# Hybrid trunk layer: pooled and state-space branches, gating, RMS-normalised output

A Trainium2 kernel in Tile, and a series of changes to it. Each change is traced through the code, then its result is given.

The kernel builds a list of steps, each a group of matmuls on the tensor engine with `pre` and `post` callbacks, and `emit` issues them in order under `tc.manual_schedule()`. In the steps, float32 operands are split into a high and a low `F32R` part, and three products are summed in PSUM. Weight chunks pass through three `raw` buffers, most activations through 32 `S` slots, and large buffers through two `Q` slots; `mm_p` and `aux_p` hold four PSUM banks each. Generators in `bg` are resumed by a clock of 2.56 per pass, so that side work runs between the steps. Tile orders the accesses to each tile, and, when all slots of its tag are taken, a new tile waits until an earlier tile of its tag is released.

## The inputs

The reference program's inputs, by name, type and shape:

~~~text
x: float32 [1, 1024, 2048]
p: float32 [1, 1, 1024, 256]
norm_gain: float32 [1, 2048]
w_in: float32 [1, 2048, 4096]
w_pool: float32 [1, 4, 256, 256]
pool_scale: float32 [1, 1024]
a_re: float32 [1, 64, 64]
a_im: float32 [1, 64, 64]
log_dt: float32 [1, 64]
b_re: float32 [1, 64, 64, 16]
b_im: float32 [1, 64, 64, 16]
c_re: float32 [1, 64, 16, 64]
c_im: float32 [1, 64, 16, 64]
d_skip: float32 [1, 1024]
w_glu: float32 [1, 1024, 2048]
w_out: float32 [1, 2048, 2048]
w_ple: float32 [1, 256, 2048]
w_ple_gate: float32 [1, 2048, 2048]
final_gain: float32 [2048]
~~~

## The kernel

This version passes the check below. Parts that the changes do not touch are left out, as marked.

~~~python
from contextlib import ExitStack
import concourse.bass as bass
import concourse.tile as tile
from concourse import mybir
from concourse._compat import with_exitstack
from concourse.masks import make_identity
F32 = mybir.dt.float32
F32R = mybir.dt.float32r
I32 = mybir.dt.int32
AF = mybir.ActivationFunctionType
ALU = mybir.AluOpType
PSUM = bass.MemoryType.PSUM
DRAM = bass.MemoryType.DRAM
P = 128
L = 1024
HT = 512
D = 2048
KD = D // P
W = 1024
KW = W // P
G = 64
N = 64
C = 16
T = 8
NC = L // T
EPS = 1e-6
A_RE_MAX = -1e-4
MAGIC = 12582912.0
NW = 6
@with_exitstack
def hybrid_trunk(ctx: ExitStack, tc: tile.TileContext, x, p, norm_gain, w_in, w_pool, pool_scale,
                 a_re, a_im, log_dt, b_re, b_im, c_re, c_im, d_skip, w_glu, w_out, w_ple,
                 w_ple_gate, final_gain, out):
    nc = tc.nc
    sp = nc.sync
    dve = nc.vector
    act = nc.scalar
    pool = nc.gpsimd
    pe = nc.tensor
    x = x[0]
    p = p[0, 0]
# ... lines 42 to 48 left out
    cst = ctx.enter_context(tc.tile_pool(name="cst", bufs=1))
    s_p = ctx.enter_context(tc.tile_pool(name="s_p", bufs=32))
    q_p = ctx.enter_context(tc.tile_pool(name="q_p", bufs=2))
    r_p = ctx.enter_context(tc.tile_pool(name="r_p", bufs=3))
    w_p = ctx.enter_context(tc.tile_pool(name="w_p", bufs=NW))
    st_p = ctx.enter_context(tc.tile_pool(name="st_p", bufs=11))
    mm_p = ctx.enter_context(tc.tile_pool(name="mm_p", bufs=4, space=PSUM))
    aux_p = ctx.enter_context(tc.tile_pool(name="aux_p", bufs=4, space=PSUM))
    dr = ctx.enter_context(tc.tile_pool(name="dr", bufs=1, space=DRAM))
    ctx.enter_context(tc.manual_schedule())
    xT_d = dr.tile([D, L], F32, name="xT_d")
    u_d = dr.tile([W, T, NC], F32, name="u_d")
    g_d = dr.tile([W, T, NC], F32, name="g_d")
    sg_d = dr.tile([W, L], F32, name="sg_d")
    pg_d = dr.tile([W, L], F32, name="pg_d")
    ya_d = dr.tile([W, L], F32, name="ya_d")
    h_d = dr.tile([D, L], F32, name="h_d")
    B_d = dr.tile([P, G, P], F32, name="B_d")
    L_d = dr.tile([P, G, P], F32, name="L_d")
    K_d = dr.tile([G * C * P + P], F32, name="K_d")
    def st(dt=F32, shape=(P, HT), name="st"):
        return st_p.tile(list(shape), dt, tag="st", name=name)
    def slot(name):
        return s_p.tile([P, 2, HT], F32R, tag="S", name=name)
    def aux(name="aux"):
        return aux_p.tile([P, HT], F32, tag="aux", name=name)
    def f(ap):
        return ap.bitcast(F32)
    def tt(eng, o, a, b, op):
        eng.tensor_tensor(out=o, in0=a, in1=b, op=op)
    def ts(eng, o, a, s1, op0, s2=None, op1=None):
        if op1 is None:
            eng.tensor_scalar(out=o, in0=a, scalar1=s1, scalar2=None, op0=op0)
        else:
            eng.tensor_scalar(out=o, in0=a, scalar1=s1, scalar2=s2, op0=op0, op1=op1)
    def stt(o, a, s, b, op0, op1):
        dve.scalar_tensor_tensor(out=o, in0=a, scalar=s, in1=b, op0=op0, op1=op1)
    par = st(name="par")[0:40, 0:P]
    sp.dma_start(out=par[0:16], in_=norm_gain[0].rearrange("(k p) -> k p", p=P))
    sp.dma_start(out=par[16:32], in_=final_gain.rearrange("(k p) -> k p", p=P))
    sp.dma_start(out=par[32:40], in_=pool_scale[0].rearrange("(k p) -> k p", p=P))
    ident = cst.tile([P, P], F32, name="ident")
    make_identity(nc, ident)
    ones = cst.tile([P, P], F32, name="ones")
    dve.memset(ones, 1.0)
    inv = cst.tile([P, 16], F32, name="inv")
    for i in range(16):
        pool.memset(inv[:, i:i + 1], 1.0 / (i + 1))
    sgn = cst.tile([P, 2], F32, name="sgn")
# ... lines 98 to 101 left out
    mhalf = cst.tile([P, 4], F32, name="mhalf")
    pool.memset(mhalf, -0.5)
    AR = cst.tile([P, 64], F32, name="AR")
    AI = cst.tile([P, 64], F32, name="AI")
    AR2 = cst.tile([P, 64], F32, name="AR2")
    AI2 = cst.tile([P, 64], F32, name="AI2")
    tA = cst.tile([P, 64], F32, name="tA")
    tB = cst.tile([P, 64], F32, name="tB")
    dT = cst.tile([16, G], F32, name="dT")
    parT = cst.tile([P, 40], F32, name="parT")
    mask = cst.tile([P, T], F32, name="mask")
    mk = st(name="mk")[0:T, 0:P]
    pool.memset(mk, 0.0)
    for i in range(T):
        pool.memset(mk.rearrange("p (c i) -> p c i", i=T)[0:T - i, :, i], 1.0)
    rstd = cst.tile([P, L], F32, tag="rs", name="rstd")
    ssq = cst.tile([P, 2, 4, 8], F32, name="ssq")
    rs4 = cst.tile([P, 2, 4], F32, name="rs4")
    chunks = []
    steps = []
    def chunk(ap, nk):
        chunks.append({"ap": ap, "nk": nk, "raw": None, "last": None})
        return len(chunks) - 1
    def step(ch, kk, mats, pre=(), post=()):
        chunks[ch]["last"] = len(steps)
        steps.append({"ch": ch, "kk": kk, "mats": mats, "pre": list(pre), "post": list(post),
                      "w": None, "nw": 1, "dur": 1.28 * len(mats)})
    def wide_step(ch, mats, post=()):
        if ch is not None:
            chunks[ch]["last"] = len(steps)
        steps.append({"ch": ch, "kk": None, "mats": mats, "pre": [], "post": list(post),
                      "w": None, "nw": 0 if ch is None else 2, "dur": 0.64 * len(mats)})
    acts = {}
    banks = {}
    bg = []
    clock = [0.0, 0.0]
    late = []
    def store(o, i, n=1):
        late.append([n, o, i])
    def emit_stores(every=False):
        for e in list(late):
            e[0] -= 1
            if e[0] < 0 or every:
                late.remove(e)
                sp.dma_start(out=e[1], in_=e[2])
    def load(c):
        ch = chunks[c]
        ch["raw"] = r_p.tile([P, 4, P], F32, tag="raw", name="raw")
        o = ch["raw"][:, 0:ch["nk"]]
        if len(ch["ap"].shape) == 2:
            o = o.rearrange("p a c -> p (a c)")
        sp.dma_start(out=o, in_=ch["ap"])
    def split(s):
        sd = steps[s]
        if sd["ch"] is None:
            return
        if sd["kk"] is None:
            raw = chunks[sd["ch"]]["raw"].rearrange("p a c -> p (a c)")
            sd["w"] = split_wide(raw)
            return
        raw = chunks[sd["ch"]]["raw"][:, sd["kk"]:sd["kk"] + 2]
        w = w_p.tile([P, 2, 2, P], F32R, tag="w", name="w")
        act.copy(out=w[:, 0], in_=raw)
        tt(dve, w[:, 1], raw, f(w[:, 0]), ALU.subtract)
        sd["w"] = w
    def split_wide(raw):
        hi, lo = (w_p.tile([P, 2, 2, P], F32R, tag="w", name="w").rearrange(
            "p a b c -> p (a b c)") for _ in range(2))
        act.copy(out=hi, in_=raw)
        tt(dve, lo, raw, f(hi), ALU.subtract)
        return hi, lo
    def run_mats(s):
        sd = steps[s]
        w = sd["w"]
        if sd["kk"] is None:
            for key, new, ak, cols, wk, start, stop in sd["mats"]:
                if start:
                    banks[key] = new()
                hi, lo = w or acts[wk]
                a = acts[ak]
                for j, (ai, b) in enumerate(((0, hi), (0, lo), (1, hi))):
                    pe.matmul(out=banks[key], lhsT=a[:, ai, cols], rhs=b, start=start and j == 0,
                              stop=stop and j == 2)
            return
        for key, ks, start, stop in sd["mats"]:
            if start:
                banks[key] = mm_p.tile([P, HT], F32, tag="mm", name="mm")
        for i in range(2):
            for j, (wi, ai) in enumerate(((0, 0), (0, 1), (1, 0))):
                for key, ks, start, stop in sd["mats"]:
                    a = acts[ks[i]]
                    pe.matmul(out=banks[key], lhsT=w[:, wi, i], rhs=a[:, ai],
                              start=start and i == 0 and j == 0, stop=stop and i == 1 and j == 2)
    SA = 4
    state = {"split": 0, "load": 0}
    def emit_loads():
        while state["load"] < len(chunks):
            c = state["load"]
            if c >= 3 and chunks[c - 3]["last"] >= state["split"]:
                return
            load(c)
            state["load"] += 1
    def emit(s):
        emit_loads()
        emit_stores()
        while (state["split"] <= min(s + SA, len(steps) - 1)
               and sum(d["nw"] for d in steps[s:state["split"] + 1]) <= NW):
            split(state["split"])
            state["split"] += 1
        sd = steps[s]
        for fn in sd["pre"]:
            fn()
        while clock[1] <= clock[0]:
            for g in list(bg):
                if next(g, "end") == "end":
                    bg.remove(g)
            clock[1] += 2.56
        run_mats(s)
        clock[0] += sd["dur"]
        for fn in sd["post"]:
            fn()
        sd["w"] = None
    def block(wap, ks, halves, akey, bkey, post):
        n = len(ks)
        for c0 in range(0, n, 4):
            nk = min(4, n - c0)
            ch = chunk(wap[:, c0:c0 + nk], nk)
            for kk in range(0, nk, 2):
                k = c0 + kk
                mats = [((bkey, h), [(akey(ks[k + i]), h) for i in range(2)], k == 0, k + 2 == n)
                        for h in halves]
                last = k + 2 == n
                step(ch, kk, mats, post=[(lambda h=h: post(h)) for h in halves] if last else ())
    xq = {}
    def x_load(h, j):
        if h and j < 6:
            xq[h, j] = s_p.tile([P, 4, 256], F32, tag="S", name="xs")
        else:
            if j % 4 == 0 or (h and j == 6):
                xq["t"] = q_p.tile([P, 4, 4, 256], F32, tag="Q", name="xq")
            xq[h, j] = xq["t"][:, j % 4]
        sp.dma_start(out=xq[h, j],
                     in_=x[h * HT:(h + 1) * HT, j * 256:(j + 1) * 256].rearrange(
                         "(t q) c -> q t c", q=P))
    def x_proc(h, j):
        xr = xq.pop((h, j))
        for d in range(2):
            k = 2 * j + d
            b = aux()
            for i in range(4):
                pe.transpose(b[:, i * P:(i + 1) * P], xr[:, i, d * P:(d + 1) * P], ident)
            xt = st(name="xt")
            act.copy(out=xt, in_=b)
            sl = slot("hn")
            acts[("hn", k), h] = sl
            ts(dve, sl[:, 0], xt, parT[:, k:k + 1], ALU.mult)
            stt(sl[:, 1], xt, parT[:, k:k + 1], f(sl[:, 0]), ALU.mult, ALU.subtract)
            store(xT_d[k * P:(k + 1) * P, h * HT:(h + 1) * HT], xt, 2)
        junk = st(name="junk")
        for i in range(4):
            act.activation(out=junk[:, 0:256], in_=xr[:, i], func=AF.Square,
                           accum_out=ssq[:, h, i, j:j + 1])
    def x_rstd_a(h):
        dve.tensor_reduce(out=rs4[:, h], in_=ssq[:, h], axis=mybir.AxisListType.X, op=ALU.add)
        ts(dve, rs4[:, h], rs4[:, h], 1.0 / D, ALU.mult, EPS, ALU.add)
        tt(pool, rs4[:, h], rs4[:, h], mhalf, ALU.pow)
    def x_rstd_d(h):
        dg = st(name="dg")
        for i in range(4):
            ts(dve, dg[:, i * P:(i + 1) * P], ident, rs4[:, h, i:i + 1], ALU.mult)
        xq["dg", h] = dg
    def x_rstd_b(h):
        b = aux()
        dg = xq.pop(("dg", h))
        for i in range(4):
            pe.matmul(out=b[:, i * P:(i + 1) * P], lhsT=ones, rhs=dg[:, i * P:(i + 1) * P],
                      start=True, stop=True)
        act.copy(out=rstd[:, h * HT:(h + 1) * HT], in_=b)
    def rs(h):
        return rstd[:, h * HT:(h + 1) * HT]
    def u_post(mb):
        def post(h):
            o = st(name="u")
            b = banks.pop((("u", mb), h))
            tt(dve, o.rearrange("p (t k) -> p k t", t=T), b.rearrange("p (k t) -> p k t", t=T),
               rs(h).rearrange("p (k t) -> p k t", t=T), ALU.mult)
            store(u_d[mb * P:(mb + 1) * P, :, h * 64:(h + 1) * 64],
                  o.rearrange("p (t k) -> p t k", t=T))
        return post
    def gate_post(nm, mb, dst):
        def post(h):
            a = st(name="ga")
            b = banks.pop(((nm, mb), h))
            tt(dve, a, b, rs(h), ALU.mult)
            s = st(name="gs")
            act.activation(out=s, in_=a, func=AF.Sigmoid)
            tt(pool if nm == "sg" else dve, s, s, a, ALU.mult)
            store(dst[mb * P:(mb + 1) * P, h * HT:(h + 1) * HT], s, 2)
        return post
    def hn_key(k):
        return ("hn", k)
    ALLK = list(range(KD))
    def in_cols(col):
        return w_in[:, :, col * P:(col + 1) * P]
    NH = 3
    for h in range(2):
        for c0 in range(0, KD, 4):
            chs = [chunk(in_cols(16 + mb)[:, c0:c0 + 4], 4) for mb in range(NH)]
            order = [(kk, mb) for kk in (0, 2) for mb in range(NH)]
            if c0 in (4, 8):
                order.sort(key=lambda a: a[1])
            for kk, mb in order:
                k = c0 + kk
                step(chs[mb], kk, [((("u", mb), h), [(("hn", k), h), (("hn", k + 1), h)],
                                    k == 0, k + 2 == KD)],
                     post=[lambda mb=mb, h=h: u_post(mb)(h)] if k + 2 == KD else ())
    for j in range(8):
        at = max(0, 3 * j - 4)
        steps[at]["pre"].append(lambda j=j: x_proc(0, j))
    for j in range(8):
        at = 3 * j + 3
        steps[at]["pre"].insert(0, lambda j=j: x_load(1, j))
        steps[at + 13]["pre"].append(lambda j=j: x_proc(1, j))
    steps[18]["pre"].append(lambda: x_rstd_a(0))
    steps[20]["pre"].append(lambda: x_rstd_d(0))
    steps[21]["pre"].append(lambda: x_rstd_b(0))
    steps[39]["pre"].append(lambda: x_rstd_a(1))
    steps[41]["pre"].append(lambda: x_rstd_d(1))
    steps[42]["pre"].append(lambda: x_rstd_b(1))
    for mb in range(NH, KW):
        block(in_cols(16 + mb), ALLK, (0, 1), hn_key, ("u", mb), u_post(mb))
    pr = {}
    def wait(n):
        for _ in range(n):
            yield
    def both(*gens):
        gens = list(gens)
        while gens:
            gens = [g for g in gens if next(g, "end") != "end"]
            yield
    def ss_prep():
        qa = q_p.tile([P, 4096], F32, tag="Q", name="qa")
        qb = q_p.tile([P, 4096], F32, tag="Q", name="qb")
        PR = qa[:, 0:576].rearrange("p (i g) -> p i g", i=9)
        PI = qa[:, 576:1152].rearrange("p (i g) -> p i g", i=9)
# ... lines 347 to 355 left out
        for j in range(2):
            sp.dma_start(out=nav[:, 0, j], in_=a_re[0])
            sp.dma_start(out=nav[:, 1, j], in_=a_im[0])
        sp.dma_start(out=na[0:64, 256:272], in_=d_skip[0].rearrange("(g c) -> g c", c=C))
        sp.dma_start(out=tmp[:, 0], in_=log_dt[0].partition_broadcast(P))
        nb = qb[0:64, 0:2048].rearrange("g (q c) -> g q c", c=C)
        for r, src in enumerate((b_re, b_im)):
            sp.dma_start(out=qb[0:64, r * 1024:(r + 1) * 1024],
                         in_=src[0].rearrange("g n c -> g (n c)"))
        yield
# ... lines 366 to 461 left out
        def bc(v):
            return v.unsqueeze(2).to_broadcast([P, G, C])
# ... lines 464 to 472 left out
    def bc4(v, g0):
        return v[:, g0:g0 + 4].unsqueeze(2).to_broadcast([P, 4, T, C])
    def pw(v, g0, i0):
        return v[:, i0:i0 + T, g0:g0 + 4].rearrange("p i g -> p g i").unsqueeze(3).to_broadcast(
            [P, 4, T, C])
# ... lines 478 to 563 left out
    V = {}
    def u_rows(dst, g0):
        sp.dma_start(out=dst.rearrange("p (g k) -> p g k", g=4),
                     in_=u_d.rearrange("(g c) t k -> (c t) g k", c=C)[:, g0:g0 + 4])
    def ss_v():
        for i in range(2):
            V[i] = q_p.tile([P, 64, 64], F32, tag="Q", name="V")
        tiles = {}
        def ld(g0):
            if g0 < G:
                bt = st(name="vb")
                ut = st(name="vu")
                sp.dma_start(out=bt.rearrange("p (g m) -> p g m", g=4), in_=B_d[:, g0:g0 + 4])
                u_rows(ut, g0)
                tiles[g0] = bt, ut
# ... lines 579 to 602 left out
    def cmul(eng, cur, prev, ar, ai, t1, t2):
        tt(eng, t1, prev, ar, ALU.mult)
        n = len(prev.shape)
        a, b = ("p (r c) -> p r c", 1) if n == 2 else ("p k (r c) -> p k r c", 2)
        sw = prev.rearrange(a, r=2)
        sw = sw[:, ::-1] if n == 2 else sw[:, :, ::-1]
        tt(eng, t2.rearrange(a, r=2), sw, ai.rearrange(a, r=2), ALU.mult)
        tt(eng, cur, cur, t1, ALU.add)
        tt(eng, cur, cur, t2, ALU.add)
    def bulk(eng, cur, prev):
        n = cur.shape[1]
        t1 = st(name="t1")[:, 0:n * 64].rearrange("p (k c) -> p k c", c=64)
        t2 = st(name="t2")[:, 0:n * 64].rearrange("p (k c) -> p k c", c=64)
        cmul(eng, cur, prev, AR.unsqueeze(1).to_broadcast([P, n, 64]),
             AI.unsqueeze(1).to_broadcast([P, n, 64]), t1, t2)
# ... lines 618 to 640 left out
    def ss_y():
        tiles = {}
        def ld(g0):
            if g0 >= G:
                return
            lt, ttl, ut, sv = (st(name=nm) for nm in ("yl", "yt", "yu", "ys"))
            sp.dma_start(out=lt.rearrange("p (g m) -> p g m", g=4), in_=L_d[:, g0:g0 + 4])
            kr = K_d[g0 * C * P:]
            sp.dma_start(out=ttl.rearrange("p (g m) -> p g m", g=4),
                         in_=bass.AP(tensor=kr.tensor, offset=kr.offset,
                                     ap=[[C, P], [C * P, 4], [1, P]]))
            u_rows(ut, g0)
            tiles[g0] = lt, ttl, ut, sv
        def mask_t(g0):
            lt, tr, ut, sv = tiles[g0]
            tm = st(name="ytm")
            tt(pool, tm.rearrange("p (g c i) -> p g i c", g=4, i=T),
               tr.rearrange("p (g i c) -> p g i c", g=4, i=T),
               mask.unsqueeze(1).unsqueeze(3).to_broadcast([P, 4, T, C]), ALU.mult)
            tiles[g0] = lt, tm, ut, sv
# ... lines 661 to 709 left out
    def ssm():
        yield from ss_prep()
        yield from both(ss_b(), ss_l())
        yield
        yield from ss_v()
        yield from ss_scan()
        yield from ss_y()
# ... lines 717 to 722 left out
    def pool_start(gi):
        pw_t["f", gi] = q_p.tile([P, 4, L], F32, tag="Q", name="pf")
    def v_post(mb):
        def post(h):
            if ("f", mb // 2) not in pw_t:
                pool_start(mb // 2)
            b = banks.pop((("pi", mb), h))
            v = pw_t["f", mb // 2][:, mb % 2, h * HT:(h + 1) * HT]
            tt(dve, v, b, rs(h), ALU.mult)
        return post
    def pool_win(gi, m):
# ... lines 734 to 752 left out
        if m == 0:
            pw_t["r", gi] = q_p.tile([P, 2, 2, L], F32R, tag="Q", name="pd")
# ... lines 755 to 762 left out
    def pg_load(mb):
        for h in range(2):
            pgt[mb, h] = st(name="pgt")
            sp.dma_start(out=pgt[mb, h], in_=pg_d[mb * P:(mb + 1) * P, h * HT:(h + 1) * HT])
    def ya_post(mb):
        def post(h):
            b = banks.pop((("pm", mb), h))
            g = pgt.pop((mb, h))
            stt(g, b, parT[:, 32 + mb:33 + mb], g, ALU.mult, ALU.mult)
            store(ya_d[mb * P:(mb + 1) * P, h * HT:(h + 1) * HT], g)
        return post
    def in_block(mb, halves=(0, 1)):
        block(in_cols(mb), ALLK, halves, hn_key, ("pi", mb), v_post(mb))
        if 1 in halves:
            steps[-1]["post"].append(lambda: bg.append(pool_win(mb // 2, mb % 2)))
    def pool_mm(gi):
        for m in range(2):
            mb = 2 * gi + m
            s0 = len(steps)
            wv = w_pool[gi].rearrange("(k q) c -> q k c", q=P)[:, :, m * P:(m + 1) * P]
            block(wv, [2 * gi, 2 * gi + 1], (0, 1), lambda k: ("pd", k), ("pm", mb), ya_post(mb))
            steps[s0 - 1]["pre"].append(lambda mb=mb: pg_load(mb))
    in_block(6)
    in_block(7)
# ... lines 787 to 794 left out
    pool_mm(0)
    i_last0 = len(steps)
    in_block(2, (1,))
    in_block(3, (1,))
    i_last1 = len(steps)
    ygt = {}
    def gT_load(ct, h):
        t = st(name="gt")
        sp.dma_start(out=t.rearrange("p (t k) -> p t k", t=T),
                     in_=g_d[ct * P:(ct + 1) * P, :, h * 64:(h + 1) * 64])
        ygt[ct, h] = t
    def gT_split(ct, h):
        t = ygt.pop((ct, h)).rearrange("p (t k) -> p t k", t=T)[:, ::-1]
        sl = slot("g")
        acts[("g", ct), h] = sl
        hi = sl[:, 0].rearrange("p (k t) -> p t k", t=T)
        lo = sl[:, 1].rearrange("p (k t) -> p t k", t=T)
        act.copy(out=hi, in_=t)
        tt(dve, lo, t, f(hi), ALU.subtract)
    def glu_post_b(j):
        def post(h):
            b = banks.pop((("gb", j), h))
            s = st(name="sb")
            act.activation(out=s, in_=b, func=AF.Sigmoid)
            tt(pool, s, s, ygt.pop(("sg", j, h)), ALU.mult)
            ygt["s", j, h] = s
        return post
    def glu_post_a(j):
        def post(h):
            a = banks.pop((("ga", j), h))
            s = ygt.pop(("s", j, h))
            tt(dve, s, a, s, ALU.mult)
            sl = slot("yb")
            acts[("yb", j), h] = sl
            act.copy(out=sl[:, 0], in_=s)
            tt(dve, sl[:, 1], s, f(sl[:, 0]), ALU.subtract)
        return post
    def sg_load(j, h):
        ygt["sg", j, h] = st(name="sgt")
        sp.dma_start(out=ygt["sg", j, h], in_=sg_d[j * P:(j + 1) * P, h * HT:(h + 1) * HT])
    GK = list(range(KW))
    def glu(j, halves):
        s0 = len(steps)
        block(w_glu[:, :, W + j * P:W + (j + 1) * P], GK, halves, lambda k: ("g", k), ("gb", j),
              glu_post_b(j))
        block(w_glu[:, :, j * P:(j + 1) * P], GK, halves, lambda k: ("g", k), ("ga", j),
              glu_post_a(j))
        for h in halves:
            steps[s0]["pre"].append(lambda h=h: sg_load(j, h))
    i_glu = len(steps)
    glu(0, (0,))
    glu(1, (0,))
    pool_mm(1)
    i_glu1 = len(steps)
    glu(0, (1,))
    glu(1, (1,))
    i_glu2 = len(steps)
    for j in range(2, KW):
        glu(j, (0, 1))
    for i in range(2 * KW):
        at = i_last0 - 8 + 3 * i // 2
        steps[at]["pre"].append(lambda i=i: gT_load(i % KW, i // KW))
        steps[max(at + 3, i_last0 + i)]["pre"].append(lambda i=i: gT_split(i % KW, i // KW))
    yat = {}
    def ya_load(ct, h):
        yat[ct, h] = st(name="yat")
        sp.dma_start(out=yat[ct, h], in_=ya_d[ct * P:(ct + 1) * P, h * HT:(h + 1) * HT])
    def ya_split(ct, h):
        t = yat.pop((ct, h))
        if h == 0:
            if ct % 4 == 0:
                yat["q", ct // 4] = q_p.tile([P, 4, 2, HT], F32R, tag="Q", name="yaq")
            sl = yat["q", ct // 4][:, ct % 4]
        else:
            sl = slot("ya")
        acts[("ya", ct), h] = sl
        act.copy(out=sl[:, 0], in_=t)
        tt(dve, sl[:, 1], t, f(sl[:, 0]), ALU.subtract)
    for ct in range(KW):
        steps[i_glu2 + 8 + 2 * ct]["pre"].append(lambda ct=ct: ya_load(ct, 0))
        steps[i_glu2 + 10 + 2 * ct]["pre"].append(lambda ct=ct: ya_split(ct, 0))
    xtl = {}
    def xt_load(mb, h):
        xtl[mb, h] = st(name="xtl")
        sp.dma_start(out=xtl[mb, h], in_=xT_d[mb * P:(mb + 1) * P, h * HT:(h + 1) * HT])
    def h_post(mb):
        def post(h):
            b = banks.pop((("h", mb), h))
            t = xtl.pop((mb, h))
            tt(dve, t, b, t, ALU.add)
            store(h_d[mb * P:(mb + 1) * P, h * HT:(h + 1) * HT], t)
        return post
    YK = [("ya", k) for k in range(KW)] + [("yb", k) for k in range(KW)]
    def o_block(mb, halves):
        block(w_out[:, :, mb * P:(mb + 1) * P], YK, halves, lambda k: k, ("h", mb), h_post(mb))
        for h in halves:
            steps[-3]["pre"].append(lambda h=h: xt_load(mb, h))
# ... lines 892 to 906 left out
    def h_load(k, h):
        hl[k, h] = st(name="hl")
        sp.dma_start(out=hl[k, h], in_=h_d[k * P:(k + 1) * P, h * HT:(h + 1) * HT])
    def h_split(k, h):
        t = hl.pop((k, h))
        sl = slot("h")
        acts[("h", k), h] = sl
        act.copy(out=sl[:, 0], in_=t)
        tt(dve, sl[:, 1], t, f(sl[:, 0]), ALU.subtract)
    def p_load(k, h):
        hl["p", k, h] = st(name="pl")
        sp.dma_start(out=hl["p", k, h].rearrange("q (t c) -> q t c", t=4),
                     in_=p[h * HT:(h + 1) * HT, k * P:(k + 1) * P].rearrange(
                         "(t q) c -> q t c", q=P))
    def p_proc(k, h):
        t = hl.pop(("p", k, h))
        b = aux()
        for i in range(4):
            pe.transpose(b[:, i * P:(i + 1) * P], t[:, i * P:(i + 1) * P], ident)
        sl = slot("p")
        acts[("p", k), h] = sl
        act.copy(out=sl[:, 0], in_=b)
        tt(dve, sl[:, 1], b, f(sl[:, 0]), ALU.subtract)
    fin = {}
    o4 = cst.tile([P, 2, 4], F32, name="o4")
    CG = 4
    GW = D // CG
    def fg_load():
        t = cst.tile([P, L], F32, tag="rs", name="fg")
        sp.dma_start(out=t, in_=final_gain[0:L].partition_broadcast(P))
        fin["fg"] = [t[:, 0:GW], t[:, GW:]] + [st(name="fg") for _ in range(2)]
        for i in range(2):
            sp.dma_start(out=fin["fg"][2 + i],
                         in_=final_gain[L + i * GW:L + (i + 1) * GW].partition_broadcast(P))
    def nat(h, tb):
        return fin["nat", h][tb // 2][:, tb % 2]
    def hs_pre(k, h):
        hs = st(name="hs")
        a = acts[("h", k), h]
        tt(pool, hs, f(a[:, 0]), f(a[:, 1]), ALU.add)
        fin["hs", k, h] = hs
    def back(k, h):
        if k == 0:
            fin["nat", h] = [q_p.tile([P, 2, D], F32, tag="Q", name="nat") for _ in range(2)]
        hs = fin.pop(("hs", k, h))
        if k % 4 == 0:
            fin["b"] = [aux("bk") for _ in range(4)]
        for tb in range(4):
            pe.transpose(fin["b"][tb][:, (k % 4) * P:(k % 4 + 1) * P],
                         hs[:, tb * P:(tb + 1) * P], ident)
    def back_copy(cg, h):
        for tb in range(4):
            o = nat(h, tb)[:, cg * GW:(cg + 1) * GW]
            if tb % 2:
                dve.tensor_copy(out=o, in_=fin["b"][tb])
            else:
                act.copy(out=o, in_=fin["b"][tb])
        del fin["b"]
    def sig(cg, h, tb):
        s = fin["s", tb] = st(name="sig")
        act.activation(out=s, in_=banks.pop(("dg", cg, h, tb)), func=AF.Sigmoid)
    def join(cg, h, tb):
        s = fin["s", tb]
        tt(dve, s, banks.pop(("dp", cg, h, tb)), s, ALU.mult)
        o = nat(h, tb)[:, cg * GW:(cg + 1) * GW]
        tt(dve, o, s, o, ALU.add)
    def squares(cg, h, tb):
        o = nat(h, tb)[:, cg * GW:(cg + 1) * GW]
        act.activation(out=fin.pop(("s", tb)), in_=o, func=AF.Square,
                       accum_out=ssq[:, h, tb, cg:cg + 1])
        if not (h and cg == CG - 1):
            tt(pool, o, o, fin["fg"][cg], ALU.mult)
    def norm(h, tb):
        r = o4[:, h, tb:tb + 1]
        dve.tensor_reduce(out=r, in_=ssq[:, h, tb, 0:CG], axis=mybir.AxisListType.X, op=ALU.add)
        ts(dve, r, r, 1.0 / D, ALU.mult, EPS, ALU.add)
        tt(pool, r, r, mhalf[:, 0:1], ALU.pow)
        return r
    def final(h):
        for tb in range(4):
            r = norm(h, tb)
            for j in range(2):
                o = nat(h, tb)[:, j * 1024:(j + 1) * 1024]
                if j:
                    act.activation(out=o, in_=o, func=AF.Identity, scale=r)
                else:
                    ts(dve, o, o, r, ALU.mult)
            store(out[h * HT + tb * P:h * HT + (tb + 1) * P], nat(h, tb))
            yield
    def last(tb):
        h, n = 1, nat(1, tb)
        r = norm(h, tb)
        o = n[:, 3 * GW:]
        stt(o, o, r, fin["fg"][3], ALU.mult, ALU.mult)
        act.activation(out=n[:, 0:1024], in_=n[:, 0:1024], func=AF.Identity, scale=r)
        o = n[:, 2 * GW:3 * GW]
        ts(dve, o, o, r, ALU.mult)
        for j in range(2):
            sp.dma_start(out=out[HT + tb * P:HT + (tb + 1) * P, j * 1024:(j + 1) * 1024],
                         in_=n[:, j * 1024:(j + 1) * 1024])
    def wide(cg, h):
        return w_ple_gate[:, :, cg * GW:(cg + 1) * GW]
    def tok(tb):
        return slice(tb * P, (tb + 1) * P)
    def mm():
        return mm_p.tile([P, HT], F32, tag="mm", name="mm")
    def embed(cg, h):
        for k in range(2):
            wide_step(chunk(w_ple[:, k, cg * GW:(cg + 1) * GW], 4),
                      [(("dp", cg, h, tb), aux, (("p", k), h), tok(tb), None, k == 0, k == 1)
                       for tb in range(4)])
    for h in range(2):
        for cg in range(CG):
            s0 = len(steps)
            if h and cg == CG - 1:
                break
            for k in range(KD):
                wide_step(chunk(w_ple_gate[:, k, cg * GW:(cg + 1) * GW], 4),
                          [(("dg", cg, h, tb), mm, (("h", k), h), tok(tb), None, k == 0,
                            k == KD - 1) for tb in range(4)],
                          post=[lambda tb=tb, cg=cg, h=h: sig(cg, h, tb) for tb in range(4)]
                          if k == KD - 1 else ())
            embed(cg, h)
            steps[-1]["post"].extend([lambda tb=tb, cg=cg, h=h: join(cg, h, tb)
                                      for tb in range(4)])
            at = s0 + (9 if h and cg == 0 else 2)
            for i in range(4):
                k = 4 * cg + i
                steps[at + i]["pre"].append(lambda k=k, h=h: hs_pre(k, h))
                steps[at + i + 1]["pre"].append(lambda k=k, h=h: back(k, h))
            steps[at + 5]["pre"].append(lambda cg=cg, h=h: back_copy(cg, h))
    i_e = len(steps)
    cg = CG - 1
    for tb in range(4):
        for c0 in range(0, KD, 4):
            wide_step(None, [(("dg", cg, 1, tb), mm, (("h", c0 + i), 1), tok(tb), ("wl", c0 + i),
                              c0 + i == 0, c0 + i == KD - 1) for i in range(4)],
                      post=[lambda tb=tb: sig(cg, 1, tb), lambda tb=tb: join(cg, 1, tb), lambda tb=tb: squares(cg, 1, tb),
                            lambda tb=tb: last(tb)][:4 if tb else 1] if c0 == 12 else ())
        if tb == 0:
            embed(cg, 1)
            steps[-1]["post"].extend([lambda: join(cg, 1, 0), lambda: squares(cg, 1, 0),
                                      lambda: last(0)])
    for i in range(4):
        k = 4 * cg + i
        steps[i_e - 4 + i]["pre"].append(lambda k=k: hs_pre(k, 1))
        steps[i_e + 1 + i // 2]["pre"].append(lambda k=k: back(k, 1))
    steps[i_e + 3]["pre"].append(lambda: back_copy(cg, 1))
    for n in range(2 * CG - 1):
        for tb in range(4):
            steps[i_d + 18 * (n + 1) + tb // 2]["pre"].append(
                lambda n=n, tb=tb: squares(n % CG, n // CG, tb))
    wl = {}
    def wl_load(k):
        wl[k] = st(name="wlr")
        sp.dma_start(out=wl[k], in_=w_ple_gate[:, k, cg * GW:])
    def wl_split(k):
        raw = wl.pop(k)
        if k < 14:
            sl = slot("wl")
            hi, lo = sl[:, 0], sl[:, 1]
        elif k == 14:
            hi, lo = st(F32R, name="wlh"), st(F32R, name="wll")
        else:
            acts["wl", k] = split_wide(raw)
            return
        acts["wl", k] = hi, lo
        act.copy(out=hi, in_=raw)
        tt(dve, lo, raw, f(hi), ALU.subtract)
    i_d1 = i_d + 18 * CG
    for k in range(KD):
        at = i_d1 + 2 + 3 * k if k < 14 else i_d1 + 48 + 2 * (k - 14)
        steps[at]["pre"].append(lambda k=k: wl_load(k))
        steps[min(at + 3, i_e) if k < 15 else i_e]["pre"].append(lambda k=k: wl_split(k))
    steps[i_d + 6]["pre"].append(fg_load)
    steps[i_d1 + 2]["pre"].append(lambda: bg.append(final(0)))
    for k in range(2):
        steps[i_c2 + 4 * k]["pre"].append(lambda k=k: p_load(k, 0))
        steps[i_c2 + 4 * k + 3]["pre"].append(lambda k=k: p_proc(k, 0))
    for k in range(KD):
        at = i_c2 + 8 + k if k < 6 else i_c2 + 24 + 1 + k
        steps[at]["pre"].append(lambda k=k: h_load(k, 0))
        steps[at + 3]["pre"].append(lambda k=k: h_split(k, 0))
    for k in range(2):
        steps[i_d1 - 12 + 2 * k]["pre"].append(lambda k=k: p_load(k, 1))
        steps[i_d1 - 9 + 2 * k]["pre"].append(lambda k=k: p_proc(k, 1))
    for k in range(KD):
        at = i_d + 10 + 3 * k if k < 14 else i_d1 - 13 + (k - 14) * 2
        steps[at]["pre"].append(lambda k=k: h_load(k, 1))
        steps[at + 2]["pre"].append(lambda k=k: h_split(k, 1))
    for j in range(2):
        x_load(0, j)
    b0 = aux()
    pe.transpose(b0[:, 0:40], par, ident[0:40, 0:40])
    pe.transpose(b0[:, 40:48], mk, ident[0:T, 0:T])
    dve.tensor_copy(out=parT, in_=b0[:, 0:40])
    dve.tensor_copy(out=mask, in_=b0[:, 40:48])
    emit_loads()
    for j in range(2, 8):
        x_load(0, j)
    for s in range(len(steps)):
        emit(s)
    assert not bg, "state-space work left over"
    emit_stores(True)
_INS = ["x", "p", "norm_gain", "w_in", "w_pool", "pool_scale", "a_re", "a_im", "log_dt", "b_re",
        "b_im", "c_re", "c_im", "d_skip", "w_glu", "w_out", "w_ple", "w_ple_gate", "final_gain"]
_OUTS = [((1, 1024, 2048), "float32")]
def kernel(**inputs):
    import numpy as _np
    import concourse.bacc as _bacc
    import concourse.tile as _tile
    from concourse import mybir as _mybir
    from concourse.bass_utils import run_bass_kernel_spmd as _run
    nc = _bacc.Bacc("TRN2", target_bir_lowering=False, num_devices=1)
    arrays, args = {}, []
    for name in _INS:
        a = _np.ascontiguousarray(inputs[name])
        arrays[f"in_{name}_dram"] = a
        args.append(nc.dram_tensor(f"in_{name}_dram", a.shape, _mybir.dt.from_np(a.dtype),
                                   kind="ExternalInput").ap())
    for i, (shape, dtype) in enumerate(_OUTS):
        dt = _mybir.dt.from_np(_np.dtype(dtype))
        args.append(nc.dram_tensor(f"out_{i}_dram", shape, dt, kind="ExternalOutput").ap())
    with _tile.TileContext(nc) as tc:
        hybrid_trunk(tc, *args)
    r = _run(nc, [arrays], core_ids=[0])
    got = tuple(r.results[0][f"out_{i}_dram"] for i in range(len(_OUTS)))
    return got[0]
~~~

## The check

Each version is built for the chip and then run in the instruction-level simulator with its race detector on. The run must end, and the outputs must be finite and agree with the reference within bounds. A version can fail by a data race (a PSUM bank conflict among them), a semaphore race, a deadlock, NaN or inf, wrong values, a read of memory that it has not written, or a refusal by the build. The simulator fills memory that was never written with NaN and refuses most reads of bytes that still belong to an earlier tile. Tile gives a tile its slot at its first write; tiles of one tag take their slots in the order in which the code first writes them, while other ready work may be reordered; a deadlock over slots is found when the kernel is built.

## Change 1, to the kernel above

~~~diff
--- before.py
+++ after.py
@@ -265,7 +265,6 @@
         dve.tensor_reduce(out=rs4[:, h], in_=ssq[:, h], axis=mybir.AxisListType.X, op=ALU.add)
         ts(dve, rs4[:, h], rs4[:, h], 1.0 / D, ALU.mult, EPS, ALU.add)
         tt(pool, rs4[:, h], rs4[:, h], mhalf, ALU.pow)
-    def x_rstd_d(h):
         dg = st(name="dg")
         for i in range(4):
             ts(dve, dg[:, i * P:(i + 1) * P], ident, rs4[:, h, i:i + 1], ALU.mult)
@@ -323,10 +322,8 @@
         steps[at]["pre"].insert(0, lambda j=j: x_load(1, j))
         steps[at + 13]["pre"].append(lambda j=j: x_proc(1, j))
     steps[18]["pre"].append(lambda: x_rstd_a(0))
-    steps[20]["pre"].append(lambda: x_rstd_d(0))
-    steps[21]["pre"].append(lambda: x_rstd_b(0))
+    steps[20]["pre"].append(lambda: x_rstd_b(0))
     steps[39]["pre"].append(lambda: x_rstd_a(1))
-    steps[41]["pre"].append(lambda: x_rstd_d(1))
     steps[42]["pre"].append(lambda: x_rstd_b(1))
     for mb in range(NH, KW):
         block(in_cols(16 + mb), ALLK, (0, 1), hn_key, ("u", mb), u_post(mb))
@@ -816,14 +813,15 @@
             b = banks.pop((("gb", j), h))
             s = st(name="sb")
             act.activation(out=s, in_=b, func=AF.Sigmoid)
-            tt(pool, s, s, ygt.pop(("sg", j, h)), ALU.mult)
             ygt["s", j, h] = s
         return post
     def glu_post_a(j):
         def post(h):
             a = banks.pop((("ga", j), h))
             s = ygt.pop(("s", j, h))
+            sg = ygt.pop(("sg", j, h))
             tt(dve, s, a, s, ALU.mult)
+            tt(pool, s, s, sg, ALU.mult)
             sl = slot("yb")
             acts[("yb", j), h] = sl
             act.copy(out=sl[:, 0], in_=s)
@@ -834,9 +832,9 @@
         sp.dma_start(out=ygt["sg", j, h], in_=sg_d[j * P:(j + 1) * P, h * HT:(h + 1) * HT])
     GK = list(range(KW))
     def glu(j, halves):
-        s0 = len(steps)
         block(w_glu[:, :, W + j * P:W + (j + 1) * P], GK, halves, lambda k: ("g", k), ("gb", j),
               glu_post_b(j))
+        s0 = len(steps)
         block(w_glu[:, :, j * P:(j + 1) * P], GK, halves, lambda k: ("g", k), ("ga", j),
               glu_post_a(j))
         for h in halves:
@@ -851,10 +849,11 @@
     i_glu2 = len(steps)
     for j in range(2, KW):
         glu(j, (0, 1))
-    for i in range(2 * KW):
-        at = i_last0 - 8 + 3 * i // 2
-        steps[at]["pre"].append(lambda i=i: gT_load(i % KW, i // KW))
-        steps[max(at + 3, i_last0 + i)]["pre"].append(lambda i=i: gT_split(i % KW, i // KW))
+    for ct in range(KW):
+        steps[i_last0 + ct]["pre"].append(lambda ct=ct: gT_load(ct, 0))
+        steps[i_last0 + ct + 4]["pre"].append(lambda ct=ct: gT_split(ct, 0))
+        steps[i_glu + ct]["pre"].append(lambda ct=ct: gT_load(ct, 1))
+        steps[i_glu + ct + 4]["pre"].append(lambda ct=ct: gT_split(ct, 1))
     yat = {}
     def ya_load(ct, h):
         yat[ct, h] = st(name="yat")
@@ -962,18 +961,13 @@
             else:
                 act.copy(out=o, in_=fin["b"][tb])
         del fin["b"]
-    def sig(cg, h, tb):
-        s = fin["s", tb] = st(name="sig")
+    def join(cg, h, tb):
+        s = st(name="sig")
         act.activation(out=s, in_=banks.pop(("dg", cg, h, tb)), func=AF.Sigmoid)
-    def join(cg, h, tb):
-        s = fin["s", tb]
         tt(dve, s, banks.pop(("dp", cg, h, tb)), s, ALU.mult)
         o = nat(h, tb)[:, cg * GW:(cg + 1) * GW]
         tt(dve, o, s, o, ALU.add)
-    def squares(cg, h, tb):
-        o = nat(h, tb)[:, cg * GW:(cg + 1) * GW]
-        act.activation(out=fin.pop(("s", tb)), in_=o, func=AF.Square,
-                       accum_out=ssq[:, h, tb, cg:cg + 1])
+        act.activation(out=s, in_=o, func=AF.Square, accum_out=ssq[:, h, tb, cg:cg + 1])
         if not (h and cg == CG - 1):
             tt(pool, o, o, fin["fg"][cg], ALU.mult)
     def norm(h, tb):
@@ -985,6 +979,7 @@
     def final(h):
         for tb in range(4):
             r = norm(h, tb)
+            yield
             for j in range(2):
                 o = nat(h, tb)[:, j * 1024:(j + 1) * 1024]
                 if j:
@@ -1024,12 +1019,11 @@
                 wide_step(chunk(w_ple_gate[:, k, cg * GW:(cg + 1) * GW], 4),
                           [(("dg", cg, h, tb), mm, (("h", k), h), tok(tb), None, k == 0,
                             k == KD - 1) for tb in range(4)],
-                          post=[lambda tb=tb, cg=cg, h=h: sig(cg, h, tb) for tb in range(4)]
+                          post=[lambda tb=tb, cg=cg, h=h: join(cg, h, tb) for tb in range(4)]
                           if k == KD - 1 else ())
-            embed(cg, h)
-            steps[-1]["post"].extend([lambda tb=tb, cg=cg, h=h: join(cg, h, tb)
-                                      for tb in range(4)])
-            at = s0 + (9 if h and cg == 0 else 2)
+                if k == 11:
+                    embed(cg, h)
+            at = s0 + (5 if h and cg == 0 else 1)
             for i in range(4):
                 k = 4 * cg + i
                 steps[at + i]["pre"].append(lambda k=k, h=h: hs_pre(k, h))
@@ -1041,21 +1035,16 @@
         for c0 in range(0, KD, 4):
             wide_step(None, [(("dg", cg, 1, tb), mm, (("h", c0 + i), 1), tok(tb), ("wl", c0 + i),
                               c0 + i == 0, c0 + i == KD - 1) for i in range(4)],
-                      post=[lambda tb=tb: sig(cg, 1, tb), lambda tb=tb: join(cg, 1, tb), lambda tb=tb: squares(cg, 1, tb),
-                            lambda tb=tb: last(tb)][:4 if tb else 1] if c0 == 12 else ())
+                      post=[lambda tb=tb: join(cg, 1, tb), lambda tb=tb: last(tb)]
+                      if tb and c0 == 12 else ())
         if tb == 0:
             embed(cg, 1)
-            steps[-1]["post"].extend([lambda: join(cg, 1, 0), lambda: squares(cg, 1, 0),
-                                      lambda: last(0)])
+            steps[-1]["post"].extend([lambda: join(cg, 1, 0), lambda: last(0)])
     for i in range(4):
         k = 4 * cg + i
-        steps[i_e - 4 + i]["pre"].append(lambda k=k: hs_pre(k, 1))
-        steps[i_e + 1 + i // 2]["pre"].append(lambda k=k: back(k, 1))
-    steps[i_e + 3]["pre"].append(lambda: back_copy(cg, 1))
-    for n in range(2 * CG - 1):
-        for tb in range(4):
-            steps[i_d + 18 * (n + 1) + tb // 2]["pre"].append(
-                lambda n=n, tb=tb: squares(n % CG, n // CG, tb))
+        steps[i_e - 2 + i]["pre"].append(lambda k=k: hs_pre(k, 1))
+        steps[i_e + i // 2]["pre"].append(lambda k=k: back(k, 1))
+    steps[i_e + 2]["pre"].append(lambda: back_copy(cg, 1))
     wl = {}
     def wl_load(k):
         wl[k] = st(name="wlr")
~~~

The change merges the helpers around `x_rstd_a` and `join`, moves the `sg` product into `glu_post_a`, reschedules `gT_load` and `gT_split`, runs `embed` after `k == 11`, and adds a yield to `final`. Two things are to be checked: whether no other `aux` tile is requested while `embed` holds four banks until `join`, and whether `final(0)` releases the `nat` buffers that `back_copy(0, 1)` needs.

A group's 18 steps now run `k` 0 to 11 at offsets 0 to 11, `embed` at 12 and 13, and `k` 12 to 15 up to 17, where `join` reads the four `dp` banks. `back` opens four banks at offset 2 and `back_copy` reads them at 6; for `h` = 1, `cg` = 0 these are 6 and 10. `p_proc(k, 1)` at `i_d1 - 9 + 2 * k` falls on offsets 9 and 11. In the final group `back_copy` is at `i_e + 2` and `embed` at `i_e + 4`. No request falls between `embed` and `join`.

`final(0)` enters `bg` at `i_d1 + 2`. A wide step adds 0.64 * 4 = 2.56 to `clock[0]`, so it is resumed once per step. Two yields for each of four `tb` put the last scaling at `i_d1 + 9`, ahead of `back_copy(0, 1)` at `i_d1 + 10`. The last store follows on `sp` at `i_d1 + 11`, behind loads whose `raw` slots need only splits emitted before `back_copy`. Nothing it waits for stands behind `back_copy`, so both `Q` slots come free.

Verdict: it passes the check.

Result: the version passed the check.

## Change 2, to the kernel above

~~~diff
--- before.py
+++ after.py
@@ -115,7 +115,7 @@
     for i in range(T):
         pool.memset(mk.rearrange("p (c i) -> p c i", i=T)[0:T - i, :, i], 1.0)
     rstd = cst.tile([P, L], F32, tag="rs", name="rstd")
-    ssq = cst.tile([P, 2, 4, 8], F32, name="ssq")
+    ssq = cst.tile([P, 2, 4, 9], F32, name="ssq")
     rs4 = cst.tile([P, 2, 4], F32, name="rs4")
     chunks = []
     steps = []
~~~

The change widens the last dimension of the `ssq` tile from eight columns to nine and leaves every reader and writer of it as it was. Two things are to be checked: whether `norm` reads only columns of `ssq` that `squares` has filled for that `h` and `tb`, and whether every column that `x_rstd_a` reduces through `ssq[:, h]` has been written by then.

`norm` takes `in_=ssq[:, h, tb, 0:CG]`, columns 0 to 3, and `squares` writes column `cg` of the same row. For `h` = 0 the last `squares` calls stand at `i_d1` and `i_d1 + 1`, and `final(0)` is appended at `i_d1 + 2`. For `h` = 1 each `last(tb)` follows its own `squares` in the `post` list, and the earlier groups are done by `i_e + 1`. A ninth column does not enter this read, so the first place holds.

`x_rstd_a` gives no last index: `in_=ssq[:, h]` now spans four token blocks of nine columns, 36 values per partition. Before it, `x_proc` writes `accum_out=ssq[:, h, i, j:j + 1]` for `j` in `range(8)`, columns 0 to 7, which is 32 values. `ssq` gets no memset. At step 18 `x_rstd_a(0)` therefore makes `dve.tensor_reduce` read four values of column 8 that no instruction has written. The simulator holds NaN there, and a chip would add stale SBUF bytes to the sum of squares behind `rstd`.

Verdict: it reads memory that it has not written, or goes out of bounds.

Result: the version read memory that it had not written, or went out of bounds.

~~~text
RuntimeError: Attempt to read data for sbuf tensor ssq_148 (id: 23) accessed memory that's partially uninitialized
~~~

## Change 3, on top of change 1

~~~diff
--- before.py
+++ after.py
@@ -1068,7 +1068,7 @@
         steps[at]["pre"].append(lambda k=k: wl_load(k))
         steps[min(at + 3, i_e) if k < 15 else i_e]["pre"].append(lambda k=k: wl_split(k))
     steps[i_d + 6]["pre"].append(fg_load)
-    steps[i_d1 + 2]["pre"].append(lambda: bg.append(final(0)))
+    steps[i_d1 + 1]["pre"].append(lambda: bg.append(final(0)))
     for k in range(2):
         steps[i_c2 + 4 * k]["pre"].append(lambda k=k: p_load(k, 0))
         steps[i_c2 + 4 * k + 3]["pre"].append(lambda k=k: p_proc(k, 0))
@@ -1077,8 +1077,8 @@
         steps[at]["pre"].append(lambda k=k: h_load(k, 0))
         steps[at + 3]["pre"].append(lambda k=k: h_split(k, 0))
     for k in range(2):
-        steps[i_d1 - 12 + 2 * k]["pre"].append(lambda k=k: p_load(k, 1))
-        steps[i_d1 - 9 + 2 * k]["pre"].append(lambda k=k: p_proc(k, 1))
+        steps[i_d1 - 9 + 2 * k]["pre"].append(lambda k=k: p_load(k, 1))
+        steps[i_d1 - 6 + 2 * k]["pre"].append(lambda k=k: p_proc(k, 1))
     for k in range(KD):
         at = i_d + 10 + 3 * k if k < 14 else i_d1 - 13 + (k - 14) * 2
         steps[at]["pre"].append(lambda k=k: h_load(k, 1))
~~~

The change starts `final(0)` one step earlier and moves `p_load` and `p_proc` for the second half three steps later. Two things are to be checked: whether each `p_proc(k, 1)` can get an `aux` bank without waiting for a `join` emitted after it, and whether every `join` of the first half precedes the `norm` calls of `final(0)`.

A group runs `k` 0 to 11, `embed` at offsets 12 and 13, and `k` 12 to 15 at 14 to 17, with `join` in the `post` of 17. `p_proc(k, 1)` now stands at `i_d1 - 6` and `i_d1 - 4`, offsets 12 and 14 of the last first-half group. `p_proc(0, 1)` takes one `aux` bank ahead of `embed`, and its readers free it. `embed` then takes all four.

At offset 14 `p_proc(1, 1)` wants a fifth bank for `pe.transpose`. The `dp` banks end with `join`, which needs the sigmoid of the `dg` banks, and those need the matmuls of `k` 12 to 15, emitted on `pe` behind these transposes. The Trainium skill's TensorE page has matmuls start and complete in program order. Transposes wait for `join`, `join` for matmuls, matmuls for transposes: four banks held, none free. `w` tiles then stay taken, splits stop, and all three `raw` slots stay held.

The last first-half `join` calls are in the `post` of `i_d1 - 1`, before `final(0)` enters at `i_d1 + 1`. That place holds, but the circle above cannot open.

Verdict: it deadlocks.

Result: the version deadlocked.

~~~text
DeadlockException: Deadlock detected!
Tile aux_12937 (needed by I-12938, InstMatmult from kernel.py::924) is waiting for a slot of tag 'aux' (without tag= or offset=, a tile's tag is its name) of pool 'aux_p' (bufs=4); all of that tag's slots are held by aux_12897, aux_12901, aux_12905, aux_12909.
Tile raw_12975 (needed by I-12976, InstDMACopy from kernel.py::153) is waiting for a slot of tag 'raw' (without tag= or offset=, a tile's tag is its name) of pool 'r_p' (bufs=3); all of that tag's slots are held by raw_12913, raw_12931, raw_12957.
If the tiles on a line above must be live at the same time, raise bufs= for their tag or give some of them another tag.
  line 1119, in kernel: with _tile.TileContext(nc) as tc:
~~~

## Change 4, on top of change 1

~~~diff
--- before.py
+++ after.py
@@ -967,7 +967,10 @@
         tt(dve, s, banks.pop(("dp", cg, h, tb)), s, ALU.mult)
         o = nat(h, tb)[:, cg * GW:(cg + 1) * GW]
         tt(dve, o, s, o, ALU.add)
-        act.activation(out=s, in_=o, func=AF.Square, accum_out=ssq[:, h, tb, cg:cg + 1])
+    def squares(cg, h, tb):
+        o = nat(h, tb)[:, cg * GW:(cg + 1) * GW]
+        act.activation(out=fin.pop(("s", tb)), in_=o, func=AF.Square,
+                       accum_out=ssq[:, h, tb, cg:cg + 1])
         if not (h and cg == CG - 1):
             tt(pool, o, o, fin["fg"][cg], ALU.mult)
     def norm(h, tb):
@@ -1068,7 +1071,7 @@
         steps[at]["pre"].append(lambda k=k: wl_load(k))
         steps[min(at + 3, i_e) if k < 15 else i_e]["pre"].append(lambda k=k: wl_split(k))
     steps[i_d + 6]["pre"].append(fg_load)
-    steps[i_d1 + 2]["pre"].append(lambda: bg.append(final(0)))
+    steps[i_d1 + 1]["pre"].append(lambda: bg.append(final(0)))
     for k in range(2):
         steps[i_c2 + 4 * k]["pre"].append(lambda k=k: p_load(k, 0))
         steps[i_c2 + 4 * k + 3]["pre"].append(lambda k=k: p_proc(k, 0))
@@ -1077,8 +1080,8 @@
         steps[at]["pre"].append(lambda k=k: h_load(k, 0))
         steps[at + 3]["pre"].append(lambda k=k: h_split(k, 0))
     for k in range(2):
-        steps[i_d1 - 12 + 2 * k]["pre"].append(lambda k=k: p_load(k, 1))
-        steps[i_d1 - 9 + 2 * k]["pre"].append(lambda k=k: p_proc(k, 1))
+        steps[i_d1 - 14 + 2 * k]["pre"].append(lambda k=k: p_load(k, 1))
+        steps[i_d1 - 11 + 2 * k]["pre"].append(lambda k=k: p_proc(k, 1))
     for k in range(KD):
         at = i_d + 10 + 3 * k if k < 14 else i_d1 - 13 + (k - 14) * 2
         steps[at]["pre"].append(lambda k=k: h_load(k, 1))
~~~

The change takes the square sums and gain product out of `join` into a function `squares`, and shifts the start of `final(0)` and the second-half `p_load` and `p_proc` earlier. Two things are to be checked: whether the `aux` banks used by `p_proc(k, 1)` are free between `back_copy` and `embed`, and whether `squares` runs for every `cg`, `h` and `tb` before `norm` reads `ssq`.

`back_copy(3, 0)` reads its four banks at offset 6 of the group that starts at `i_d1 - 18`, and `embed` opens four at offset 12. `steps[i_d1 - 11 + 2 * k]` puts `p_proc(k, 1)` at offsets 7 and 9. Each call takes one `aux` bank, and its readers, `act.copy` and the subtract, are emitted in the same call. The banks are free in that window, so the first place holds.

In the version it starts from, the accumulating Square stood in `join` and ran for 2 * 4 * 4 = 32 combinations. It is now in `squares`, yet the `post` lists of the wide steps name only `join` and `last` and no other list names `squares`, so `squares` is called 0 times. `norm` reads `ssq[:, h, tb, 0:CG]`, where columns 0 to 3 still hold what `x_proc` wrote: square sums of `x` for `j` 0 to 3. Those bytes are written, so no read is refused. The scale `r` comes from half of each input row instead of from `nat`, and the product with `fin["fg"][cg]` is lost in seven of eight groups. `out` receives wrong values.

Verdict: it gives wrong values.

Result: the version gave wrong values.

~~~text
output 0 (1, 1024, 2048): relative error 1.625e+02 (under 2e-2 is asked for); farthest at (0, 565, 2017): 17708.72265625 for 37.74408721923828
~~~
